# A change to a kernel

A Trainium2 kernel in raw Bass. Each change is traced through the code before it is run; then its result is given, and at the end why.

## The inputs

From the reference program:

~~~python
D_MODEL = 1024
BATCH = 1
SEQ = 256
DEPTH = 2
PLE_DIM = 256
N_NORMS = 6
EPS = 1e-6
D_RNN = 1024
N_RNN_BLOCKS = 16
RNN_BLOCK = D_RNN // N_RNN_BLOCKS
CONV_WIDTH = 4
LRU_C = 8.0
N_DIFF_HEADS = 8
DIFF_HEAD_DIM = 64
DIFF_V_DIM = 2 * DIFF_HEAD_DIM
D_QK = N_DIFF_HEADS * 2 * DIFF_HEAD_DIM
D_ATTN = N_DIFF_HEADS * DIFF_V_DIM
ROPE_THETA = 10000.0
Q_BLOCK = 128
D_FF = 3584
N_EXPERTS = 8
TOP_K = 2
N_DENSE_LAYERS = (DEPTH + 1) // 2
N_MOE_LAYERS = DEPTH // 2
D_IN = 2 * D_RNN + 2 * D_QK + D_ATTN + 2 * D_MODEL
SPLIT_POINTS = (D_RNN, 2 * D_RNN, 2 * D_RNN + D_QK, 2 * D_RNN + 2 * D_QK,
                2 * D_RNN + 2 * D_QK + D_ATTN, 2 * D_RNN + 2 * D_QK + D_ATTN + D_MODEL)
kernel_name = 'hybrid_rglru_diffattn_moe_block'
~~~

The reference program's inputs, by name, type and shape:

~~~text
x: float32 [1, 256, 1024]
p: float32 [2, 1, 256, 256]
positions: int32 [1, 256]
norm_g: float32 [2, 6, 1024]
w_in: float32 [2, 1024, 7168]
conv_w: float32 [2, 4, 1024]
conv_b: float32 [2, 1024]
lru_wa: float32 [2, 16, 64, 64]
lru_ba: float32 [2, 1024]
lru_wx: float32 [2, 16, 64, 64]
lru_bx: float32 [2, 1024]
lru_lam: float32 [2, 1024]
diff_lambda: float32 [2, 4, 64]
subln_g: float32 [2, 128]
w_proj_a: float32 [2, 1024, 1024]
w_proj_b: float32 [2, 1024, 1024]
w_out: float32 [2, 1024, 1024]
ffn_w_gate: float32 [1, 1024, 3584]
ffn_w_up: float32 [1, 1024, 3584]
ffn_w_down: float32 [1, 3584, 1024]
router_w: float32 [1, 1024, 8]
moe_w_gate: float32 [1, 8, 1024, 3584]
moe_w_up: float32 [1, 8, 1024, 3584]
moe_w_down: float32 [1, 8, 3584, 1024]
ple_w_proj: float32 [2, 256, 1024]
ple_w_gate: float32 [2, 1024, 1024]
~~~

## The kernel

This version passes the check below. Parts that the changes do not touch are left out, as marked.

~~~python
import math
from contextlib import ExitStack
import numpy as np
import concourse.bass as bass
from concourse import mybir
ALU = mybir.AluOpType
ACT = mybir.ActivationFunctionType
AX = mybir.AxisListType
F32 = mybir.dt.float32
F32R = mybir.dt.float32r
I32 = mybir.dt.int32
P = 128
D = 1024
SEQ = 256
DEPTH = 2
KT = D // P
BLK = SEQ // P
# ... lines 18 to 22 left out
HD = 64
# ... lines 24 to 33 left out
SPL = 3
# ... lines 35 to 37 left out
PP0 = MIX
FFN0 = PP0 + 1
GATE0 = FFN0 + FFN
BASE = (0, GATE0 + 4)
# ... lines 42 to 48 stand in the diff
SLOTS = MAX_JOBS * TOKENS
assert FFN % RAW == 0 and FFN % SPL == 0
def bass_hybrid_rglru_diffattn_moe(nc, x, p, positions, norm_g, w_in, conv_w, conv_b, lru_wa, lru_ba, lru_wx,
                                   lru_bx, lru_lam, diff_lambda, subln_g, w_proj_a, w_proj_b, w_out, ffn_w_gate,
                                   ffn_w_up, ffn_w_down, router_w, moe_w_gate, moe_w_up, moe_w_down, ple_w_proj,
                                   ple_w_gate, inv_freq, out):
    ctx = ExitStack()
    with ctx:
# ... lines 57 to 66 left out
        whi = [keep(f"whi{i}", [P, CH], F32R) for i in range(SPL)]
        wlo = [keep(f"wlo{i}", [P, CH], F32R) for i in range(SPL)]
        X = keep("X", [P, BLK, D])
        PF = keep("PF", [P, DEPTH, PKT, SEQ])
        IDENT = keep("IDENT", [P, P])
# ... lines 72 to 78 left out
        V1 = keep("V1", [P, 98])
        V2 = keep("V2", [P, P])
        SPLAM = keep("SPLAM", [P, DEPTH * KT])
        GSUB = keep("GSUB", [P, DEPTH])
        NLAM = keep("NLAM", [P, DEPTH])
# ... lines 84 to 89 left out
        SM = keep("SM", [P, 144])
# ... lines 91 to 98 left out
        KB = 1024
# ... lines 100 to 179 left out
        PT = at("PT", o_rt, [P, DEPTH * BLK, PLE])
        R1 = at("R1", o_rt + 4 * KB, [98, P])
        R2 = at("R2", o_rt + 5 * KB, [P, P])
        DL = at("DL", o_rt + 6 * KB, [P, DEPTH * 4, HD])
        POSI = at("POSI", o_gel, [P, SEQ], I32)
        POSF = at("POSF", o_gel + KB, [P, SEQ])
        TT = at("TT", o_gel + 2 * KB, [P, 4, SEQ])
        IFR = at("IFR", o_gel + 6 * KB, [P, 1])
# ... lines 188 to 197 left out
        B = [ctx.enter_context(nc.psum_tensor(f"bank{i}", [P, 512], F32)) for i in range(8)]
        def sem(name):
            return ctx.enter_context(nc.semaphore(name))
        s_w = [sem(f"s_w{i}") for i in range(RAW)]
        s_hi = sem("s_hi")
        s_lo = sem("s_lo")
# ... lines 204 to 209 stand in the diff
        s_bdz = sem("s_bdz")
        s_pool = sem("s_pool")
        s_ac = sem("s_ac")
        s_dc = sem("s_dc")
        s_tq = sem("s_tq")
        s_tb = sem("s_tb")
        s_tc = sem("s_tc")
        s_g = sem("s_g")
        s_gh = sem("s_gh")
        s_r0 = sem("s_r0")
        s_r1 = sem("s_r1")
        s_c0 = sem("s_c0")
        s_c1 = sem("s_c1")
        s_c2 = sem("s_c2")
# ... lines 224 to 350 left out
        def _(sp):
            def load(b, jobs, src, k):
                if isinstance(jobs, int) and b + FFN * jobs < RAW:
                    pass
                else:
                    sp.wait_ge(s_lo, 2 * (b - RAW + 1) + 2 * FFN * jobs)
                sp.dma_start(raw[b % RAW][:, :].rearrange("p (k n) -> p k n", k=k), src).then_inc(s_w[b % RAW], 16)
            def mixer(layer):
# ... lines 359 to 367 stand in the diff
                        sp.dma_start(RW[:, :, :], rows(router_w[0])).then_inc(s_ld2, 16)
                    col = GROUP[c // 4] * D + (c % 4) * 256
                    load(b + c, 0, wi[:, :, col:col + 256], 8)
                for n, w in enumerate((w_proj_a, w_proj_b)):
                    for c in range(4):
                        load(b + 28 + 4 * n + c, 0, rows(w[layer])[:, :, 256 * c:256 * c + 256], 8)
                quarters(b + 36, 0, w_out[layer])
            def quarters(b, jobs, w):
                for c in range(4):
                    kk = 4 * (c % 2)
                    load(b + c, jobs, rows(w)[:, kk:kk + 4, half(c // 2)], 4)
            def embed(b, layer):
                load(b, 0, rows(ple_w_proj[layer]), 2)
            def expert(jobs, e):
                wg, wu, wd = (w[0, bass.ds(e, 1)].rearrange("a (k p) n -> p (a k) n", p=P)
                              for w in (moe_w_gate, moe_w_up, moe_w_down))
                for f in range(7):
                    for n, w in enumerate((wg, wu)):
                        for h in range(2):
                            load(MOE0 + 4 * f + 2 * n + h, jobs, w[:, 4 * h:4 * h + 4, 512 * f:512 * f + 512], 4)
                for d in range(14):
# ... lines 389 to 396 stand in the diff
            for s in range(2):
                load(FFN0 + 2 * s, 0, gate[:, :, 256 * s:256 * s + 256], 8)
                load(FFN0 + 2 * s + 1, 0, up[:, :, 256 * s:256 * s + 256], 8)
            with sp.Fori(0, 2) as it:
                for s in range(2, 8):
                    for n, w in enumerate((gate, up)):
                        b = FFN0 + 2 * s + n
                        sp.wait_ge(s_lo, 2 * (b - RAW + 1) + 24 * it)
                        sp.dma_start(raw[b % RAW][:, :].rearrange("p (k n) -> p k n", k=8),
                                     w[:, :, bass.ds(it * 1536 + 256 * s, 256)]).then_inc(s_w[b % RAW], 16)
            for d in range(14):
                load(FFN0 + GU + d, 0, rows(ffn_w_down[0])[:, 2 * d:2 * d + 2, :], 2)
# ... lines 409 to 411 left out
            with sp.Fori(0, EXPERTS) as j:
                expert(j, j)
            sp.wait_ge(r_j, 1)
            jobs = sp.value_load(JINFO[0:1, 0:1], min_val=EXPERTS, max_val=MAX_JOBS)
            for extra in range(MAX_EXTRA):
                with sp.If(jobs > EXPERTS + extra):
                    e = sp.value_load(JINFO[0:1, 1 + extra:2 + extra], min_val=0, max_val=EXPERTS - 1)
                    expert(EXPERTS + extra, e)
            quarters(MOE0, jobs, ple_w_gate[1])
            for blk in range(BLK):
                for h in range(2):
                    sp.wait_ge(s_xn, xcount(5, blk, h))
                    sp.dma_start(out[0, P * blk:P * blk + P, half(h)], X[:, blk, half(h)]).then_inc(s_out, 16)
# ... lines 425 to 431 stand in the diff
            pool.memset(MASK[:, :], 0.0).then_inc(s_pool, 1)
            pool.memset(EPSC[:, :], EPS).then_inc(s_pool, 1)
            pool.memset(RIN[:, :, 0:3], 0.0).then_inc(s_pool, 1)
            pool.memset(JR[:, :, EXPERTS:], -1.0).then_inc(s_pool, 1)
            pool.memset(JC[:, :, EXPERTS:], 0.0).then_inc(s_pool, 1)
# ... lines 437 to 445 stand in the diff
            pool.affine_select(out=sw[:, :, 1, :], in_=sw[:, :, 1, :], compare_op=ALU.not_equal, fill=1.0, base=0,
                               pattern=[[-64, 2], [-1, 32]], channel_multiplier=1).then_inc(s_pool, 1)
            pool.affine_select(out=BEFORE[:, :], in_=BEFORE[:, :], compare_op=ALU.is_gt, fill=0.0, base=0,
                               pattern=[[1, P]], channel_multiplier=-1).then_inc(s_pool, 1)
            pool.affine_select(out=MASK[:, P:SEQ], in_=MASK[:, P:SEQ], compare_op=ALU.is_ge, fill=NEG, base=0,
                               pattern=[[-1, P]], channel_multiplier=1).then_inc(s_pool, 1)
            def gates(layer):
                for kind, w in enumerate((lru_wa, lru_wx)):
# ... lines 454 to 461 stand in the diff
            gain_row(GROW[0], 0, 1, s_g)
            pool.wait_ge(f_l, FT // 2)
            gain_row(GROW[1], 0, 3, s_g)
# ... lines 465 to 467 left out
            pool.memset(BD[:, :, :, :], 0.0).then_inc(s_bdz, 1)
            pool.memset(RIN[:, :, 0:3], 0.0).then_inc(s_bdz, 1)
            pool.wait_ge(s_bdz, 3)
# ... lines 471 to 477 left out
            pool.iota(TW[:, :, :, 0], [[P, BLK], [0, 2]], base=0, channel_multiplier=1,
# ... lines 479 to 526 left out
        def _(act):
            chain = [0]
            def link(ins):
                chain[0] += 1
                ins.then_inc(s_ac, 1)
                act.wait_ge(s_ac, chain[0])
            for s, n in ((m_s, 2), (m_y, 2)):
# ... lines 534 to 541 stand in the diff
                      lru_lam.rearrange("l (t p) -> (l t) p", p=P)):
                n = v.shape[0]
                load(R2[at_row:at_row + n, :], v, s_ld1)
                at_row += n
            def hi(b, jobs=0):
                act.wait_ge(s_w[b % RAW], 16 * (b // RAW + 1) + 16 * (FFN // RAW) * jobs)
                for e in range(2):
                    if not (isinstance(jobs, int) and b + FFN * jobs < SPL):
                        act.wait_ge(s_pe, 2 * (b - SPL) + e + 1 + 2 * FFN * jobs)
                    r = slice(HC * e, HC * e + HC)
                    nc.scalar.activation(whi[b % SPL][:, r], raw[b % RAW][:, r], ACT.Copy).then_inc(s_hi, 1)
            def gcol(layer, n, t):
                i = (layer * N_NORMS + n) * KT + t
                return V1[:, i:i + 1]
# ... lines 556 to 582 left out
            def square_x(m, b):
                for h in range(2):
# ... lines 585 to 588 left out
                    square(X[:, b, half(h)], ssx(b, h), s_xq)
# ... lines 590 to 594 left out
            def gained(m, b, h, dst, s):
# ... lines 596 to 598 left out
                for i in range(4):
                    t = 4 * h + i
                    ins = nc.scalar.activation(dst[:, t, P * b:P * b + P], bank[:, P * i:P * i + P], ACT.Copy,
                                               scale=gcol(layer, n, t))
# ... lines 603 to 631 stand in the diff
            def table(f):
                if tables[0]:
                    act.wait_ge(s_tb, tables[0])
                tables[0] += 1
# ... lines 636 to 640 left out
            def gate_functions(layer, j):
                for t in (2 * j, 2 * j + 1):
# ... lines 643 to 645 left out
                    link(nc.scalar.activation(T2[:, t, :], bank[:, 0:SEQ], ACT.Sigmoid, bias=V2[:, 80 + col:81 + col]))
                    nc.scalar.activation(IG[:, t, :], bank[:, SEQ:], ACT.Sigmoid, bias=V2[:, 96 + col:97 + col])
                    if layer == 0 and t == 0:
                        act.wait_ge(s_c2, 1)
                    ins = nc.scalar.activation(T2[:, t, :], T2[:, t, :], ACT.Tanh, scale=SPLAM[:, col:col + 1])
                    ins.then_inc(s_ga, 1)
            def mixer(layer):
# ... lines 653 to 659 stand in the diff
                        n = 8 * layer + i
                        if i >= 2:
                            act.wait_ge(s_qr, n - 1)
                        nc.scalar.activation(QT[:, i % 2, :, :], bank2(c % 3), ACT.Copy).then_inc(s_eva, 1)
                    elif 12 <= c < 16:
                        if c == 12:
                            act.wait_ge(s_rc, 6 * layer + 2)
                        for k in range(BLK):
                            ins = nc.scalar.activation(V[:, k, 256 * (c - 12):256 * (c - 11)],
                                                       B[c % 3][:, 256 * k:256 * k + 256], ACT.Copy,
# ... lines 670 to 674 left out
                    elif c == 22:
                        act.wait_ge(s_y, layer + 1)
                        nc.scalar.activation(YAH[:, :, :], GEL[:, :, :], ACT.Copy).then_inc(s_yh, 1)
# ... lines 678 to 683 left out
                    if c == 7:
                        nc.scalar.activation(T2[:, :, :], T2[:, :, :], ACT.Copy, bias=1.0).then_inc(s_den, 1)
                    if c in (12, 16):
# ... lines 687 to 689 left out
                        nc.scalar.activation(r, r, ACT.Copy, bias=-1.0, scale=2.0).then_inc(s_al, 1)
                    h = c - 14
                    if 0 <= h < HEADS:
# ... lines 693 to 695 left out
                        for m in range(2):
                            nc.scalar.activation(sc[:, P * m:P * m + P], sc[:, P * m:P * m + P], ACT.Exp,
                                                 bias=AMX[:, q, m:m + 1], scale=HD ** -0.5,
                                                 accum_out=ASUM[:, q, m:m + 1])
                        for m in range(2):
                            r = sc[:, SEQ * (m + 1):SEQ * (m + 2)]
                            ins = nc.scalar.activation(r, r, ACT.Exp, bias=AMX[:, q, 2 + m:3 + m], scale=HD ** -0.5,
# ... lines 703 to 710 left out
                    if 0 <= h < HEADS:
# ... lines 712 to 715 left out
                        nc.scalar.activation(WT[:, h % 2, :], B[6][:, 0:384], ACT.Copy).then_inc(s_wc, 1)
# ... lines 717 to 735 left out
                    if c in (29, 30):
                        g = c - 29
                        act.wait_ge(s_yf, 2 * layer + g + 1)
                        nc.scalar.activation(YBH[:, 4 * g:4 * g + 4, :], OALL[:, 4 * g:4 * g + 4, :],
                                             ACT.Copy).then_inc(s_ybh, 1)
                    if 32 <= c < 36:
                        i = c - 32
                        act.wait_ge(s_m, 4 * layer + i + 1)
                        nc.scalar.activation(pair(YAH, i), pair(SGB, i), ACT.Copy, scale=0.5).then_inc(s_mh, 1)
            def split_p(layer):
                nc.scalar.activation(PHI[:, :, :], PF[:, layer, :, :], ACT.Copy).then_inc(s_ph, 1)
            def embed(layer, b, h):
# ... lines 748 to 751 left out
                nc.scalar.activation(PP[layer][:, b, half(h)], B[PP_BANK[b][h]][:, :], ACT.Copy).then_inc(s_pp, 1)
# ... lines 753 to 786 left out
            def dense(s, b, it):
                for n in range(2):
                    nb = b + n + SPL
                    act.wait_ge(s_w[nb % RAW], 16 * (nb // RAW + 1) + 32 * it)
                    for e in range(2):
                        act.wait_ge(s_pe, 2 * (b + n) + e + 1 + 24 * it)
                        r = slice(HC * e, HC * e + HC)
                        nc.scalar.activation(whi[nb % SPL][:, r], raw[nb % RAW][:, r], ACT.Copy).then_inc(s_hi, 1)
# ... lines 795 to 798 left out
                nc.scalar.activation(FH[:, bass.ds(2 * s, 2), :] if not isinstance(s, int) else pair(FH, s),
                                     FA[:, q, :].rearrange("p (t s) -> p t s", t=2), ACT.Copy).then_inc(f_h, 1)
# ... lines 801 to 876 left out
            for n in range(4):
                if n == 3:
                    act.wait_ge(r_d, 1)
                    nc.scalar.activation(SM[:, 52:54], SM[:, 50:52], ACT.Exp).then_inc(r_e, 1)
                act.wait_ge(r_ht, n + 1)
                nc.scalar.activation(HTH[:, n // 2, half(n % 2)], HTOK[:, n // 2, half(n % 2)],
                                     ACT.Copy).then_inc(r_th, 1)
            for u in range(2):
                act.wait_ge(m_t0, 2 * u + 1)
                nc.scalar.activation(XGH[:, 4 * u:4 * u + 4, :], B[G_BANK[u]][:, :].rearrange("p (t s) -> p t s", t=4),
                                     ACT.Copy).then_inc(m_gh, 1)
# ... lines 888 to 891 left out
            with act.Fori(0, jobs) as j:
                nc.scalar.activation(JUNK[:, :], EPSC[:, :], ACT.Silu)
                for c in range(FFN):
# ... lines 895 to 906 left out
                    if c % 4 == 2 and 6 <= c <= 30:
                        f = (c - 6) // 4
                        act.wait_ge(m_t, 7 * j + f + 1)
                        nc.scalar.activation(ATH[:, 4 * f:4 * f + 4, :], B[6][:, :].rearrange("p (t s) -> p t s", t=4),
                                             ACT.Copy).then_inc(m_th, 1)
                    if c in TURN_X:
                        u = TURN_X.index(c)
                        act.wait_ge(m_g, 2 * j + u + 1)
                        nc.scalar.activation(XGH[:, 4 * u:4 * u + 4, :],
                                             B[7][:, :].rearrange("p (t s) -> p t s", t=4), ACT.Copy).then_inc(m_gh, 1)
# ... lines 917 to 947 left out
        def _(dve):
# ... lines 949 to 953 left out
            def link(ins):
                dve.wait_ge(s_dc, mark(ins))
# ... lines 956 to 960 left out
            def lo(b, jobs=0):
                for e in range(2):
                    lo_half(b, e, jobs)
            def lo_half(b, e, jobs=0):
                dve.wait_ge(s_hi, 2 * b + e + 1 + 2 * FFN * jobs)
                r = slice(HC * e, HC * e + HC)
                v.tensor_tensor(wlo[b % SPL][:, r], raw[b % RAW][:, r], whi[b % SPL][:, r].bitcast(F32),
                                ALU.subtract).then_inc(s_lo, 1)
            for s, n in ((f_g, 2), (f_a, 2), (m_a, 2), (m_tl, 1)):
                dve.sem_inc(s, n)
            def gcol(layer, n, t):
                i = (layer * N_NORMS + n) * KT + t
                return V1[:, i:i + 1]
            def rest(m, b, h):
# ... lines 975 to 977 left out
                for i in range(4):
                    t = 4 * h + i
                    ins = v.scalar_tensor_tensor(out=HL[:, t, P * b:P * b + P], in0=bank[:, P * i:P * i + P],
                                                 scalar=gcol(layer, n, t), in1=HH[:, t, P * b:P * b + P].bitcast(F32),
                                                 op0=ALU.mult, op1=ALU.subtract)
# ... lines 983 to 986 left out
            def bias_x(m, b):
                dve.wait_ge(s_xq, 4 * m + 2 * b + 1)
                v.tensor_scalar(stat(BX, b), ssx(b, 0), 1.0 / D, EPS, ALU.mult, ALU.add).then_inc(s_xb, 1)
            def inverse_x(m, b):
                dve.wait_ge(s_xs, 2 * m + b + 1)
                v.reciprocal(stat(RC, b), stat(DX, b)).then_inc(s_rc, 1)
# ... lines 993 to 1007 left out
            def add_z(n, b):
                dve.wait_ge(s_zs, 2 * n + b + 1)
                link(v.reciprocal(stat(RZ, b), stat(DZ, b)))
                for h in range(2):
                    dve.wait_ge(s_dc, last_g[h])
                    v.scalar_tensor_tensor(out=X[:, b, half(h)], in0=ZG[n][:, half(h)], scalar=stat(RZ, b),
                                           in1=X[:, b, half(h)], op0=ALU.mult, op1=ALU.add).then_inc(s_xn, 1)
            def scaled(dst, src):
                return v.tensor_tensor(dst, src, RINV[:, :].unsqueeze(1).to_broadcast([P, 2, SEQ]), ALU.mult)
            def convolve(layer, j):
# ... lines 1018 to 1024 stand in the diff
                        u = U[:, t, :]
                        r = RIN[:, t, tap:tap + SEQ]
                        if tap == 0:
                            col = 64 + layer * KT + t
                            ins = v.tensor_scalar(u, r, w, V2[:, col:col + 1], ALU.mult, ALU.add)
# ... lines 1030 to 1038 left out
            def recurrence_input(layer, i):
# ... lines 1040 to 1043 left out
                link(v.reciprocal(T2[:, i, :], T2[:, i, :]))
# ... lines 1045 to 1079 left out
            def difference(layer, h):
                n, q = HEADS * layer + h, h % 2
                dve.wait_ge(s_ex, n + 1)
                link(v.reciprocal(AR[:, q, :], ASUM[:, q, :]))
                odd = AR[:, q, :].rearrange("p (b m) -> p b m", m=2)[:, :, 1]
                v.tensor_scalar(odd, odd, NLAM[:, layer:layer + 1], None, ALU.mult)
# ... lines 1086 to 1093 left out
            def normalise_heads(layer, g):
                ms, o = (t[:, 4 * g:4 * g + 4, :] for t in (MSALL, OALL))
                dve.wait_ge(s_os, 2 * layer + g + 1)
                v.scalar_tensor_tensor(out=o, in0=o, scalar=GSUB[:, layer:layer + 1], in1=ms, op0=ALU.mult,
                                       op1=ALU.mult).then_inc(s_yf, 1)
            def split_heads(layer, g):
                dve.wait_ge(s_ybh, 2 * layer + g + 1)
# ... lines 1101 to 1138 stand in the diff
                        rotate(layer, c - 5)
                    if 16 <= c < 20:
                        if c == 16:
                            dve.wait_ge(s_bl, KT * (layer + 1))
# ... lines 1143 to 1162 left out
                    if c == 23:
                        dve.wait_ge(s_wt, HEADS * (layer + 1))
                        dve.wait_ge(s_yh, layer + 1)
                        v.tensor_tensor(YAL[:, :, :], GEL[:, :, :], YAH[:, :, :].bitcast(F32),
                                        ALU.subtract).then_inc(s_ya, 1)
# ... lines 1168 to 1173 left out
                    if 19 <= c < 27:
                        h = c - 19
                        dve.wait_ge(s_oe, HEADS * layer + h + 1)
                        v.reciprocal(MSALL[:, h, :], MSALL[:, h, :]).then_inc(s_or, 1)
# ... lines 1178 to 1181 left out
                    if 32 <= c < 36:
# ... lines 1183 to 1188 left out
                        v.scalar_tensor_tensor(out=pair(YAL, i), in0=pair(SGB, i), scalar=0.5,
                                               in1=pair(YAH, i).bitcast(F32), op0=ALU.mult,
                                               op1=ALU.subtract).then_inc(s_ml, 1)
            def split_p(layer):
                dve.wait_ge(s_ph, layer + 1)
                v.tensor_tensor(PLO[:, :, :], PF[:, layer, :, :], PHI[:, :, :].bitcast(F32),
                                ALU.subtract).then_inc(s_pl, 1)
            def embedded(layer, b, h):
                i = 4 * layer + order(2, b, h)
                dve.wait_ge(s_pp, 4 * layer + 4)
# ... lines 1199 to 1242 stand in the diff
            bias_z(0, 0)
            lo(MIX - 1)
            bias_z(0, 1)
            lo(PP0)
# ... lines 1247 to 1249 left out
            lo(FFN0)
# ... lines 1251 to 1256 left out
            lo(FFN0 + 1)
            for b in range(BLK):
                bias_x(1, b)
            for b in range(BLK):
                inverse_x(1, b)
            lo(FFN0 + 2)
            def dense(s, b, it):
                q = (b - FFN0) // 2 % 2
                fs, fa = (t[:, q, :].rearrange("p (t s) -> p t s", t=2) for t in (FS, FA))
                for n in range(2):
                    nb = b + n + SPL
                    for e in range(2):
                        dve.wait_ge(s_hi, 2 * nb + e + 1 + 24 * it)
                        r = slice(HC * e, HC * e + HC)
                        v.tensor_tensor(wlo[nb % SPL][:, r], raw[nb % RAW][:, r], whi[nb % SPL][:, r].bitcast(F32),
                                        ALU.subtract).then_inc(s_lo, 1)
# ... lines 1273 to 1284 left out
                v.tensor_tensor(FL[:, to, :], fa, FH[:, to, :].bitcast(F32), ALU.subtract).then_inc(f_l, 1)
# ... lines 1286 to 1290 left out
            for d in range(12):
                lo(FFN0 + GU + d + SPL)
# ... lines 1293 to 1382 left out
            v.tensor_tensor(SM[:, 50:52], SM[:, 50:52], STAT[:, 8 + 2 * RC:10 + 2 * RC], ALU.mult).then_inc(r_d, 1)
            def tokens_rest(n):
                dve.wait_ge(r_th, n + 1)
                r = (slice(None), n // 2, half(n % 2))
                v.tensor_tensor(HTL[r[0], r[1], r[2]], HTOK[r[0], r[1], r[2]], HTH[r[0], r[1], r[2]].bitcast(F32),
                                ALU.subtract).then_inc(r_tl, 1)
# ... lines 1389 to 1431 left out
            v.tensor_copy(JINFO[:, :], SM[:, 140:144]).then_inc(r_j, 1)
# ... lines 1433 to 1468 left out
            with dve.Fori(0, jobs) as j:
                for c in range(FFN):
# ... lines 1471 to 1485 left out
                    if c % 4 == 2 and 6 <= c <= 30:
                        f = (c - 6) // 4
                        dve.wait_ge(m_th, 7 * j + f + 1)
                        v.tensor_tensor(ATL[:, 4 * f:4 * f + 4, :], B[6][:, :].rearrange("p (t s) -> p t s", t=4),
                                        ATH[:, 4 * f:4 * f + 4, :].bitcast(F32), ALU.subtract).then_inc(m_tl, 1)
                    if c in TURN_X:
                        u = TURN_X.index(c)
                        dve.wait_ge(m_gh, 2 * j + 2 + u + 1)
                        v.tensor_tensor(XGL[:, 4 * u:4 * u + 4, :], B[7][:, :].rearrange("p (t s) -> p t s", t=4),
                                        XGH[:, 4 * u:4 * u + 4, :].bitcast(F32), ALU.subtract).then_inc(m_gl, 1)
# ... lines 1496 to 1537 left out
        def _(pe):
# ... lines 1539 to 1563 left out
            def chunk8_first(b, m, bank, jobs=0):
# ... lines 1565 to 1575 left out
                for k in range(KT):
                    if k % 4 == 0:
                        pe.wait_ge(s_hl, hcount(m, 1, k // 4))
                    for t in range(2):
                        cols = slice(256 * k + P * t, 256 * k + P * t + P)
                        ins = mm(out[t], whi[b % SPL][:, cols], HL[:, k, :], start=False, stop=k == KT - 1,
# ... lines 1582 to 1607 left out
            def tokens8_first(b, m, blk, h, bank, release, jobs, middle=None):
                x = slice(P * blk, P * blk + P)
                pe.wait_ge(s_hh, hcount(m, blk, h))
                for k in range(4):
                    if k % 2 == 0:
                        split(b, k // 2, jobs)
                    mm(B[bank][:, :], HH[:, 4 * h + k, x], whi[b % SPL][:, half(k)], start=k + h == 0, stop=False,
                       skip_group_check=True)
                    mm(B[bank][:, :], HH[:, 4 * h + k, x], wlo[b % SPL][:, half(k)], start=False, stop=False,
# ... lines 1617 to 1620 left out
                for k in range(4):
                    ins = mm(B[bank][:, :], HL[:, 4 * h + k, x], whi[b % SPL][:, half(k)], start=False,
# ... lines 1623 to 1626 left out
            def turn_x(m, b, h, free=None):
# ... lines 1628 to 1635 left out
                for i in range(4):
                    t = 4 * h + i
                    ins = nc.tensor.transpose(B[T_BANK[m][b][h]][:, P * i:P * i + P], X[:, b, P * t:P * t + P],
                                              IDENT[:, :])
                ins.then_inc(s_tp, 1)
            def idle_work(bank, n):
                for _ in range(n):
# ... lines 1643 to 1658 stand in the diff
                for layer in range(DEPTH):
                    for k in range(PKT):
                        for b in range(BLK):
                            ins = nc.tensor.transpose(B[4 + layer][:, SEQ * k + P * b:SEQ * k + P * b + P],
                                                      PT[:, BLK * layer + b, P * k:P * k + P], IDENT[:, :])
                    ins.then_inc(s_tq, 1)
# ... lines 1665 to 1696 left out
            def turn(layer, h):
# ... lines 1698 to 1702 left out
                for i, c in enumerate((0, SEQ, SEQ + P)):
                    ins = nc.tensor.transpose(B[6][:, P * i:P * i + P], sc[:, c:c + P], IDENT[:, :])
# ... lines 1705 to 1722 left out
            def mixer(layer):
                b = BASE[layer]
                for c in range(MIX - 4):
# ... lines 1726 to 1740 left out
                    elif c < 32:
                        if c == 28:
                            pe.wait_ge(s_ya, layer + 1)
                        chunk8(b + c, (YAH, YAL), bank)
# ... lines 1745 to 1750 stand in the diff
                        gate_products(layer, 2 * (c - 2))
                        gate_products(layer, 2 * (c - 2) + 1)
                    if 5 <= c < 13:
# ... lines 1754 to 1907 left out
            with pe.Fori(0, jobs) as j:
                for c in range(FFN):
# ... lines 1910 to 1913 left out
                    if c < GU:
                        f, part = c // 4, c % 4
                        bank = 2 * (f % 2) + part // 2
                        if part % 2 == 0:
                            pe.wait_ge(m_a if part else m_s, 7 * j + (f + 1 if f else 2))
# ... lines 1919 to 1974 left out
def kernel(**inputs):
# ... lines 1976 to 1982 left out
    given['inv_freq'] = _np.tile(freq.astype(_np.float32), 4).reshape(P, 1)
# ... lines 1984 to 1991 left out
~~~

## The check

Each version is built for the chip and then run in the instruction-level simulator with its race detector on. The run must end, and the outputs must be finite and agree with the reference within bounds. A version can fail by a data race, a semaphore race, a deadlock, NaN or inf, wrong values, a read of memory that it has not written, or a refusal by the build. The simulator fills memory that was never written with NaN and refuses most reads of bytes that still belong to an earlier tile. The race detector takes semaphore waits and drains, with what follows from them, as order. Queue order serves between TensorE's matmuls and transposes, except in the row-tile case below; on another engine it does not order a compute instruction's write after an earlier compute instruction's read, whatever the distance. It also counts as data races, when nothing orders them, two engines on one PSUM bank and 32-partition quadrant, reads included; two matmuls from different row tiles of one tiling mode into one bank and quadrant; and two Pool instructions in which different Q7 cores both read or both write the same 16 partitions, the cores being counted from each operand's start partition. A wait on an engine's compute instruction covers its earlier compute instructions. Most reads of SBUF or PSUM bytes last written under another tensor's name are refused, padding included.

## Change 1, to the kernel above

~~~diff
--- before.py
+++ after.py
@@ -42,7 +42,7 @@
 PLEP1 = BASE[1] + MIX
 MOE0 = PLEP1 + 1
 GROUP = (1, 2, 3, 4, 0, 5, 6)
-N_LD0, N_LD1, N_LD2 = 2, 7, 3
+N_LD0, N_LD1, N_LD2, N_LDG = 2, 5, 3, 2
 TURN_X = (31, 34)
 LISTED = 8
 LATE = 38
@@ -204,6 +204,10 @@
         s_pe = sem("s_pe")
         s_ld0 = sem("s_ld0")
         s_ld1 = sem("s_ld1")
+        s_ldg = sem("s_ldg")
+        s_id = sem("s_id")
+        s_k = sem("s_k")
+        s_c3 = sem("s_c3")
         s_ld2 = sem("s_ld2")
         s_ldx = [sem(f"s_ldx{b}") for b in range(BLK)]
         s_bd = sem("s_bd")
@@ -359,9 +363,7 @@
                 b = BASE[layer]
                 wi = rows(w_in[layer])
                 for c in range(28):
-                    if layer == 0 and c == 1:
-                        sp.wait_ge(s_ld1, 16 * N_LD1)
-                    if layer == 0 and c == 2:
+                    if layer == 0 and c == 3:
                         sp.dma_start(DL[:, :, :],
                                      diff_lambda.rearrange("l j d -> (l j) d").partition_broadcast(P)).then_inc(s_ld2, 16)
                         sp.dma_start(PT[:, :, :], p.rearrange("l b (k t) d -> t (l b k) d", t=P)).then_inc(s_ld2, 16)
@@ -389,8 +391,6 @@
                     load(MOE0 + GU + d, jobs, wd[:, 2 * d:2 * d + 2, :], 2)
             for blk in range(BLK):
                 sp.dma_start(X[:, blk, :], x[0, P * blk:P * blk + P, :]).then_inc(s_ldx[blk], 16)
-            sp.dma_start(POSI[:, :], positions.partition_broadcast(P)[:, 0, :]).then_inc(s_ld0, 16)
-            sp.dma_start(IFR[:, :], inv_freq).then_inc(s_ld0, 16)
             mixer(0)
             embed(PP0, 0)
             gate, up = rows(ffn_w_gate[0]), rows(ffn_w_up[0])
@@ -425,7 +425,10 @@
             sp.wait_ge(s_out, 64)
         @block.gpsimd
         def _(pool):
-            pool.memset(IDENT[:, :], 0.0).then_inc(s_pool, 1)
+            pool.memset(IDENT[:, :], 0.0).then_inc(s_id, 1)
+            pool.wait_ge(s_id, 1)
+            pool.affine_select(out=IDENT[:, :], in_=IDENT[:, :], compare_op=ALU.not_equal, fill=1.0, base=0,
+                               pattern=[[-1, P]], channel_multiplier=1).then_inc(s_id, 1)
             pool.memset(SWAP[:, :], 0.0).then_inc(s_pool, 1)
             pool.memset(ONES[:, :], 1.0).then_inc(s_pool, 1)
             pool.memset(BEFORE[:, :], 1.0).then_inc(s_pool, 1)
@@ -437,9 +440,7 @@
             pool.memset(BD[:, :, :, :], 0.0).then_inc(s_bdz, 1)
             pool.iota(IOTA[:, :], [[1, P]], base=0, channel_multiplier=0,
                       allow_small_or_imprecise_dtypes=True).then_inc(s_pool, 1)
-            pool.wait_ge(s_pool, 10)
-            pool.affine_select(out=IDENT[:, :], in_=IDENT[:, :], compare_op=ALU.not_equal, fill=1.0, base=0,
-                               pattern=[[-1, P]], channel_multiplier=1).then_inc(s_pool, 1)
+            pool.wait_ge(s_pool, 9)
             sw = SWAP[:, :].rearrange("p (g h j) -> p g h j", g=2, h=2)
             pool.affine_select(out=sw[:, :, 0, :], in_=sw[:, :, 0, :], compare_op=ALU.not_equal, fill=-1.0, base=-32,
                                pattern=[[-64, 2], [-1, 32]], channel_multiplier=1).then_inc(s_pool, 1)
@@ -454,8 +455,67 @@
                     pairs = w[layer].rearrange("(t h) c d -> h c t d", h=2)
                     for h in range(2):
                         pool.dma_start(BD[HD * h:HD * h + HD, kind, :, HD * h:HD * h + HD], pairs[h]).then_inc(s_bd, 16)
+            known = [0]
+            def link(ins):
+                known[0] += 1
+                ins.then_inc(s_k, 1)
+                pool.wait_ge(s_k, known[0])
+            g = nc.gpsimd
+            pool.wait_ge(s_ld0, 16 * N_LD0)
+            link(g.tensor_copy(POSF[:, :], POSI[:, :]))
+            link(g.tensor_scalar(TT[:, 0, :], POSF[:, :], IFR[:, 0:1], None, ALU.mult))
+            magic = 1.5 * 2.0 ** 23
+            link(g.tensor_scalar(TT[:, 1, :], TT[:, 0, :], 1.0 / (2 * math.pi), None, ALU.mult))
+            link(g.tensor_scalar(TT[:, 1, :], TT[:, 1, :], magic, None, ALU.add))
+            link(g.tensor_scalar(TT[:, 1, :], TT[:, 1, :], -magic, None, ALU.add))
+            c1 = 6.28125
+            c2 = math.floor((2 * math.pi - c1) * 2.0 ** 20) / 2.0 ** 20
+            c3 = 2 * math.pi - c1 - c2
+            for c in (c1, c2, c3):
+                link(g.tensor_scalar(TT[:, 2, :], TT[:, 1, :], -c, None, ALU.mult))
+                link(g.tensor_tensor(TT[:, 0, :], TT[:, 2, :], TT[:, 0, :], ALU.add))
+            link(g.tensor_scalar(TT[:, 0, :], TT[:, 0, :], 3.1415925, -3.1415925, ALU.min, ALU.max))
+            link(g.tensor_scalar(TT[:, 2, :], TT[:, 0, :], 0.0, 2.0, ALU.max, ALU.mult))
+            link(g.tensor_tensor(TT[:, 2, :], TT[:, 2, :], TT[:, 0, :], ALU.subtract))
+            g.tensor_scalar(TT[:, 1, :], TT[:, 2, :], -1.0, math.pi / 2, ALU.mult, ALU.add).then_inc(s_r0, 1)
             pool.wait_ge(s_bdz, 1)
             gates(0)
+            pool.wait_ge(s_tc, 2)
+            pool.wait_ge(s_ld2, 16 * N_LD2)
+            lam = V2[:, 112:128]
+            link(g.tensor_scalar(SM[:, 16:32], lam, 0.0, 2.0, ALU.max, ALU.mult))
+            link(g.tensor_tensor(SM[:, 16:32], lam, SM[:, 16:32], ALU.subtract))
+            link(g.tensor_scalar(SM[:, 32:48], lam, -1.0, 0.0, ALU.mult, ALU.max))
+            dl = DL[:, :, :].rearrange("p (a b) d -> p a b d", b=2)
+            link(g.tensor_tensor(TT[:, 3, :].rearrange("p (a d) -> p a d", a=4), dl[:, :, 0, :], dl[:, :, 1, :],
+                                 ALU.mult))
+            for n in (32, 16, 8, 4, 2, 1):
+                part = TT[:, 3, :].rearrange("p (a d) -> p a d", a=4)
+                ins = g.tensor_tensor(part[:, :, 0:n], part[:, :, 0:n], part[:, :, n:2 * n], ALU.add)
+                if n > 1:
+                    link(ins)
+            ins.then_inc(s_c0, 1)
+            pool.wait_ge(s_c1, 2)
+            for layer in range(DEPTH):
+                init = 0.8 - 0.6 * math.exp(-0.3 * layer)
+                link(g.tensor_tensor(NLAM[:, layer:layer + 1], SM[:, 65 + 2 * layer:66 + 2 * layer],
+                                     SM[:, 64 + 2 * layer:65 + 2 * layer], ALU.subtract))
+                link(g.tensor_scalar(NLAM[:, layer:layer + 1], NLAM[:, layer:layer + 1], -init, None, ALU.add))
+                link(g.tensor_scalar(GSUB[:, layer:layer + 1], V1[:, 96 + layer:97 + layer], 1.0 - init, None,
+                                     ALU.mult))
+            pool.wait_ge(s_c3, 1)
+            y, s1, s2, poly = SM[:, 0:16], SM[:, 72:88], SM[:, 88:104], SM[:, 104:120]
+            link(g.tensor_tensor(s1, s1, y, ALU.mult))
+            link(g.tensor_tensor(s2, s1, s1, ALU.mult))
+            link(g.tensor_scalar(poly, s2, 1.0 / 17, None, ALU.mult))
+            for n in (15, 13, 11, 9, 7, 5, 3):
+                link(g.tensor_scalar(poly, poly, 1.0 / n, None, ALU.add))
+                link(g.tensor_tensor(poly, poly, s2, ALU.mult))
+            link(g.tensor_scalar(poly, poly, 1.0, None, ALU.add))
+            link(g.tensor_tensor(poly, poly, s1, ALU.mult))
+            link(g.tensor_scalar(poly, poly, 2.0, None, ALU.mult))
+            link(g.tensor_tensor(poly, poly, SM[:, 32:48], ALU.add))
+            g.tensor_scalar(SPLAM[:, :], poly, 4.0, None, ALU.mult).then_inc(s_c2, 1)
             def gain_row(dst, layer, n, s):
                 pool.dma_start(dst[:, :], norm_g[layer, n:n + 1].partition_broadcast(P)[:, 0, :]).then_inc(s, 16)
             pool.wait_ge(s_yb, 2)
@@ -534,8 +594,10 @@
                 act.sem_inc(s, n)
             def load(dst, src, s):
                 act.dma_start(dst, src).then_inc(s, 16)
-            load(R1[0:96, :], norm_g.rearrange("l n (t p) -> (l n t) p", p=P), s_ld1)
-            load(R1[96:98, :], subln_g, s_ld1)
+            load(R1[0:96, :], norm_g.rearrange("l n (t p) -> (l n t) p", p=P), s_ldg)
+            load(R1[96:98, :], subln_g, s_ldg)
+            load(POSI[:, :], positions.partition_broadcast(P)[:, 0, :], s_ld0)
+            load(IFR[:, :], inv_freq, s_ld0)
             at_row = 0
             for v in (conv_w.rearrange("l j (t p) -> (l j t) p", p=P), conv_b.rearrange("l (t p) -> (l t) p", p=P),
                       lru_ba.rearrange("l (t p) -> (l t) p", p=P), lru_bx.rearrange("l (t p) -> (l t) p", p=P),
@@ -603,29 +665,31 @@
                 ins.then_inc(s, 1)
             def high(m, b, h):
                 gained(m, b, h, HH, s_hh)
+            act.wait_ge(s_tq, 1)
+            nc.scalar.activation(V1[:, :], B[3][:, 0:98], ACT.Copy).then_inc(s_tc, 1)
+            act.wait_ge(s_tc, 1)
+            for b in range(BLK):
+                high(0, b, 0)
+            hi(0)
+            for b in range(BLK):
+                high(0, b, 1)
+            hi(1)
+            act.wait_ge(s_tq, 2)
+            nc.scalar.activation(V2[:, :], B[3][:, 128:256], ACT.Copy).then_inc(s_tc, 1)
             for b in range(BLK):
                 square_x(0, b)
             for b in range(BLK):
                 root_x(0, b)
-            hi(0)
+            hi(2)
             act.wait_ge(s_r0, 1)
             nc.scalar.activation(SIN[:, :], TT[:, 0, :], ACT.Sin).then_inc(s_r1, 1)
             nc.scalar.activation(COS[:, :], TT[:, 1, :], ACT.Sin).then_inc(s_r1, 1)
-            act.wait_ge(s_tq, 1)
-            nc.scalar.activation(V1[:, :], B[3][:, 0:98], ACT.Copy).then_inc(s_tc, 1)
-            nc.scalar.activation(V2[:, :], B[3][:, 128:256], ACT.Copy).then_inc(s_tc, 1)
-            act.wait_ge(s_tc, 2)
-            for h in range(2):
-                for b in range(BLK):
-                    high(0, b, h)
-            for b in range(1, SPL):
-                hi(b)
             def constants():
                 act.wait_ge(s_c0, 1)
                 nc.scalar.activation(SM[:, 0:16], SM[:, 16:32], ACT.Exp).then_inc(s_c1, 1)
-                nc.scalar.activation(SM[:, 64:68], SM[:, 68:72], ACT.Exp).then_inc(s_c1, 1)
+                nc.scalar.activation(SM[:, 64:68], TT[:, 3, :].rearrange("p (a d) -> p a d", a=4)[:, :, 0], ACT.Exp).then_inc(s_c1, 1)
                 for n in range(2):
-                    act.wait_ge(s_tq, 2 + n)
+                    act.wait_ge(s_tq, 3 + n)
                     nc.scalar.activation(PF[:, n, :, :], B[4 + n][:, :].rearrange("p (t s) -> p t s", t=2),
                                          ACT.Copy).then_inc(s_tc, 1)
             tables = [0]
@@ -653,7 +717,7 @@
                 b = BASE[layer]
                 for c in range(MIX - 4):
                     hi(b + c + SPL)
-                    if c == 1 and layer == 0:
+                    if c == 0 and layer == 0:
                         constants()
                     if 4 <= c < 12:
                         i = c - 4
@@ -1018,7 +1082,7 @@
                 link(scaled(RIN[:, 2 * j:2 * j + 2, 3:], bank2(j % 3)))
                 dve.sem_inc(s_evd, 1)
                 if j == 0:
-                    dve.wait_ge(s_bdz if layer else s_pool, 3 if layer else 15)
+                    dve.wait_ge(s_bdz if layer else s_pool, 3 if layer else 13)
                 for tap in range(4):
                     for t in (2 * j, 2 * j + 1):
                         w = V2[:, (layer * 4 + tap) * KT + t:(layer * 4 + tap) * KT + t + 1]
@@ -1101,38 +1165,26 @@
                 r = lambda t: t[:, 4 * g:4 * g + 4, :]
                 v.tensor_tensor(r(YBL), r(OALL), r(YBH).bitcast(F32), ALU.subtract).then_inc(s_yb, 1)
             def constants():
-                dve.wait_ge(s_c1, 2)
-                for layer in range(DEPTH):
-                    init = 0.8 - 0.6 * math.exp(-0.3 * layer)
-                    link(v.tensor_tensor(NLAM[:, layer:layer + 1], SM[:, 65 + 2 * layer:66 + 2 * layer],
-                                         SM[:, 64 + 2 * layer:65 + 2 * layer], ALU.subtract))
-                    v.tensor_scalar(NLAM[:, layer:layer + 1], NLAM[:, layer:layer + 1], -init, None, ALU.add)
-                    v.tensor_scalar(GSUB[:, layer:layer + 1], V1[:, 96 + layer:97 + layer], 1.0 - init, None, ALU.mult)
-                y, s1, s2, poly = SM[:, 0:16], SM[:, 72:88], SM[:, 88:104], SM[:, 104:120]
-                link(v.tensor_scalar(s1, y, 2.0, None, ALU.add))
-                link(v.reciprocal(s1, s1))
-                link(v.tensor_tensor(s1, s1, y, ALU.mult))
-                link(v.tensor_tensor(s2, s1, s1, ALU.mult))
-                link(v.tensor_scalar(poly, s2, 1.0 / 17, None, ALU.mult))
-                for n in (15, 13, 11, 9, 7, 5, 3):
-                    link(v.scalar_tensor_tensor(out=poly, in0=poly, scalar=1.0 / n, in1=s2, op0=ALU.add, op1=ALU.mult))
-                link(v.scalar_tensor_tensor(out=poly, in0=poly, scalar=1.0, in1=s1, op0=ALU.add, op1=ALU.mult))
-                link(v.scalar_tensor_tensor(out=poly, in0=poly, scalar=2.0, in1=SM[:, 32:48], op0=ALU.mult, op1=ALU.add))
-                v.tensor_scalar(SPLAM[:, :], poly, 4.0, None, ALU.mult).then_inc(s_c2, 1)
+                dve.wait_ge(s_c1, 1)
+                s1 = SM[:, 72:88]
+                link(v.tensor_scalar(s1, SM[:, 0:16], 2.0, None, ALU.add))
+                v.reciprocal(s1, s1).then_inc(s_c3, 1)
             def mixer(layer):
                 b = BASE[layer]
                 for c in range(MIX - 4):
                     if c == 6:
                         input_gates(layer)
                     lo(b + c + SPL)
+                    if c == 0 and layer == 0:
+                        constants()
                     if c == 0:
                         inverse_row(2 * layer + 1, 3)
+                        if layer == 0:
+                            dve.wait_ge(s_tc, 2)
                     if c < 4:
                         if c == 1 and layer == 0:
                             dve.wait_ge(s_r1, 2)
                         convolve(layer, c)
-                    if c == 1 and layer == 0:
-                        constants()
                     if c == 4:
                         tables_scaled(layer)
                     if 5 <= c < 13:
@@ -1199,44 +1251,17 @@
                 dve.wait_ge(s_pg, i)
                 z = Z[layer][:, b, half(h)]
                 v.tensor_tensor(z, z, PP[layer][:, b, half(h)], ALU.mult).then_inc(s_zp, 1)
-            dve.wait_ge(s_ld0, 16 * N_LD0)
-            link(v.tensor_copy(POSF[:, :], POSI[:, :]))
-            link(v.tensor_scalar(TT[:, 0, :], POSF[:, :], IFR[:, 0:1], None, ALU.mult))
-            magic = 1.5 * 2.0 ** 23
-            link(v.tensor_scalar(TT[:, 1, :], TT[:, 0, :], 1.0 / (2 * math.pi), None, ALU.mult))
-            link(v.tensor_scalar(TT[:, 1, :], TT[:, 1, :], magic, None, ALU.add))
-            link(v.tensor_scalar(TT[:, 1, :], TT[:, 1, :], -magic, None, ALU.add))
-            c1 = 6.28125
-            c2 = math.floor((2 * math.pi - c1) * 2.0 ** 20) / 2.0 ** 20
-            c3 = 2 * math.pi - c1 - c2
-            for c in (c1, c2, c3):
-                link(v.scalar_tensor_tensor(out=TT[:, 0, :], in0=TT[:, 1, :], scalar=-c, in1=TT[:, 0, :],
-                                            op0=ALU.mult, op1=ALU.add))
-            link(v.tensor_scalar(TT[:, 0, :], TT[:, 0, :], 3.1415925, -3.1415925, ALU.min, ALU.max))
-            link(v.scalar_tensor_tensor(out=TT[:, 2, :], in0=TT[:, 0, :], scalar=-1.0, in1=TT[:, 0, :],
-                                        op0=ALU.mult, op1=ALU.max))
-            v.tensor_scalar(TT[:, 1, :], TT[:, 2, :], -1.0, math.pi / 2, ALU.mult, ALU.add).then_inc(s_r0, 1)
-            for b in range(BLK):
-                bias_x(0, b)
-            for b in range(BLK):
-                inverse_x(0, b)
             lo(0)
-            dve.wait_ge(s_tc, 2)
+            dve.wait_ge(s_tc, 1)
             for h in range(2):
                 for b in range(BLK):
                     rest(0, b, h)
-            for b in range(1, SPL):
-                lo(b)
-            dve.wait_ge(s_tc, 2)
-            dve.wait_ge(s_ld2, 16 * N_LD2)
-            lam = V2[:, 112:128]
-            v.scalar_tensor_tensor(out=SM[:, 16:32], in0=lam, scalar=-1.0, in1=lam, op0=ALU.mult, op1=ALU.min)
-            v.tensor_scalar(SM[:, 32:48], lam, -1.0, 0.0, ALU.mult, ALU.max)
-            dl = DL[:, :, :].rearrange("p (a b) d -> p a b d", b=2)
-            link(v.tensor_tensor(TT[:, 3, :].rearrange("p (a d) -> p a d", a=4), dl[:, :, 0, :], dl[:, :, 1, :],
-                                 ALU.mult))
-            v.tensor_reduce(SM[:, 68:72], TT[:, 3, :].rearrange("p (a d) -> p a d", a=4), AX.X,
-                            ALU.add).then_inc(s_c0, 1)
+            lo(1)
+            for b in range(BLK):
+                bias_x(0, b)
+            for b in range(BLK):
+                inverse_x(0, b)
+            lo(2)
             mixer(0)
             split_p(0)
             gain_z(0, 0, 0)
@@ -1643,16 +1668,20 @@
                     mm(B[bank][:, 0:SEQ], ONES[:, :], COS[:, :], start=True, stop=True)
             def inverse_row(m, bank):
                 pe.wait_ge(s_rc, 2 * m + 2)
+                if m == 0:
+                    pe.wait_ge(s_tc, 2)
                 for b in range(BLK):
                     ins = nc.tensor.transpose(B[bank][:, P * b:P * b + P], stat(RC, b).to_broadcast([P, P]),
                                               IDENT[:, :])
                 ins.then_inc(s_rt, 1)
-            pe.wait_ge(s_pool, 15)
+            pe.wait_ge(s_id, 2)
             for h in range(2):
                 for b in range(BLK):
                     turn_x(0, b, h)
+            pe.wait_ge(s_ldg, 16 * N_LDG)
+            nc.tensor.transpose(B[3][:, 0:98], R1[:, :], IDENT[0:98, 0:98]).then_inc(s_tq, 1)
             pe.wait_ge(s_ld1, 16 * N_LD1)
-            nc.tensor.transpose(B[3][:, 0:98], R1[:, :], IDENT[0:98, 0:98])
+            pe.wait_ge(s_tc, 1)
             nc.tensor.transpose(B[3][:, 128:256], R2[:, :], IDENT[:, :]).then_inc(s_tq, 1)
             def turn_p():
                 pe.wait_ge(s_ld2, 16 * N_LD2)
@@ -1745,6 +1774,8 @@
                     else:
                         ready = lambda k: pe.wait_ge(s_yb, 2 * layer + k // 4 + 1) if k % 4 == 0 else None
                         chunk8(b + c, (YBH, YBL), bank, ready if c == 32 else None)
+                    if c == 0 and layer == 0:
+                        pe.wait_ge(s_pool, 13)
                     if c == 1 and layer == 0:
                         turn_p()
                     if 2 <= c < 6:
~~~

### Trace

1. Hunks in order.
 - Constants: `N_LD1` 7 to 5, new `N_LDG` 2.
 - Four new semaphores: `s_ldg`, `s_id`, `s_k`, `s_c3`.
 - SP: the `s_ld1` wait goes; the `DL`/`PT`/`RW` loads move from `c == 2` to `c == 3`; the `POSI` and `IFR` loads leave SP.
 - Pool: `IDENT` is built first under `s_id`; the middle `s_pool` wait becomes 9; the angle arithmetic on `TT`, the lambda arithmetic and the `SPLAM` polynomial arrive.
 - ACT: `R1` loads count on `s_ldg`; `POSI`/`IFR` loads arrive; the start-up is reordered; `constants()` moves to `c == 0`, reads `TT[:, 3]`, and waits `s_tq` 3 and 4.
 - DVE: the convolution waits for 13; the arithmetic leaves except an add and a reciprocal; the start-up is reordered.
 - PE: waits on `s_id`, `s_ldg`, `s_tc`; two `s_tq` increments; `s_pool` 13 after chunk 0.

2. Counts. The memsets left on `s_pool` are SWAP, ONES, BEFORE, MASK, EPSC, RIN, JR, JC, which is 8; the iota makes 9. The selects are SWAP twice, BEFORE, MASK, giving 13. `s_id` reaches 2. `s_ld1` serves conv_w, conv_b, lru_ba, lru_bx, lru_lam: 5 loads. `s_ldg` has 2 and `s_ld0` has 2. `s_tq` gets R1=1, R2=2, `turn_p`=3 and 4, matching `3 + n`. `s_tc` keeps V1=1, V2=2, PF=3 and 4. All agree with the printed waits.

3. Bank 3. PE writes columns 0:98, and ACT copies them after `s_tq` 1. Could the R2 transpose collide with that copy? `pe.wait_ge(s_tc, 1)` stands before it. ACT reads 128:256 after `s_tq` 2. The next writer, `inverse_row` with `m == 0`, waits `s_tc` 2, so both reads are finished. No two engines meet there.

4. Start-up cycle. PE: turns of X after `s_id` 2, R1, then `s_tc` 1, R2. ACT: V1, `high(0,b,0)`, `hi(0)`, `high(0,b,1)`, `hi(1)`, then `s_tq` 2. DVE: `lo(0)` needs `hi(0)`; `rest` for h=0 and h=1 needs the high parts, which ACT issues without DVE; `lo(1)`; then the statistics from `square_x` and `root_x`; `lo(2)`. `root_x` needs `bias_x`, which DVE reaches after `lo(1)`, and ACT has issued `hi(1)`. ACT then waits `s_r0` from Pool, which needs only `s_ld0`. The first hi chunks wait on no `s_pe`. The order of high parts stays (h,b) = 00, 01, 10, 11, as in `rest`. No cycle.

5. First mixer trip. ACT at c=0: `hi(3)` waits `s_pe` 1 and 2, that is, chunk 0. Then `constants()` waits `s_c0`. Pool gives it after `s_tc` 2 and `s_ld2` 48; SP issues those loads after chunks 0 to 2 and before the load of chunk 3, so no later chunk is needed. ACT next waits `s_tq` 3, which PE gives in `turn_p` at c=1. Does chunk 1 need anything from ACT after `hi(3)`? Its hi and lo were made at start-up, and PE at c=0, apart from start-up work, waits only for Pool's 13. DVE at c=0: `lo(3)` follows `hi(3)`; then `s_c1` 1; then `s_c3`. Pool waits `s_c1` 2, then `s_c3`. ACT's `s_c2` wait comes later, in `gate_functions`. The chain ends. A middle trip such as c=5 adds no wait here, and the last c meets none of the new lines.

6. Pool arithmetic. `link` waits after each instruction, so reads of previous results are ordered, and the write-after-read cases too; the Trainium skill warns that consecutive Pool instructions are no barrier between its cores, and these waits answer it. The two unlinked ends are the `TT[:, 1]` write, which Pool does not touch again, and the n=1 add, after which Pool waits `s_c1` 2, itself behind `s_c0`. All operands are in SBUF and start at partition 0. The `[P,1]` scalar `IFR` is fp32 like the angles.

7. Values. 2·max(x,0) − x is |x|; lam − 2·max(lam,0) is −|lam|. The three reduction steps add −c·k in the same order. The halving adds run 32, 16, 8, 4, 2, 1 over d=64; the halves are disjoint, and element 0 of each of 4 groups holds the sum. The Exp reads `[:, :, 0]`, shape [P,4], into `SM[:, 64:68]`. The polynomial does (poly + 1/n)·s2 for the same n, then +1, ·s1, ·2, + `SM[:, 32:48]`, ·4. It equals the removed lines up to rounding.

8. Dropped waits. ACT no longer waits `s_tc` 2. Does it read V2 without order after its own copy? `act.wait_ge(s_c0, 1)` comes first, and Pool reached that after `s_tc` 2. V1 has `act.wait_ge(s_tc, 1)`. DVE reads V2 in `convolve` after its new `s_tc` 2 wait. NLAM and GSUB are now Pool's, with readers on DVE: Pool links them before `s_c2`, ACT waits on it in `gate_functions` for layer 0, and later ACT signals such as `s_ex` and `s_os` carry it to DVE. Closed by transitivity.

9. Aliased bytes. `TT` shares `o_gel` with the space of POSI and IFR: POSI 0–1 KiB, POSF 1–2, TT 2–6, IFR at 6; disjoint. ACT's Exp on `TT[:, 3]` is the late reader. A later GEL write there comes after `s_c1` to Pool and `s_c2` back to ACT. DL at `o_rt` + 6 KiB was DVE's to read and is now Pool's; that read precedes `s_c0`, hence `s_c1`, which DVE awaits at c=0. R2 ends at 5.5 KiB, so the DL load needs no wait on it, and the removed SP wait protected nothing printed.

10. ONES, SWAP and the rest. PE now learns of them after chunk 0; rotation and gate products come later. The calls of `idle_work` are left out, so an early ONES read cannot be settled. DVE still waits for 13 before the taps read RIN's left margin.

11. Weighing. Counts, banks, order and arithmetic close. The riskiest new access is ACT's Exp of `TT[:, 3]` under bytes shared with GEL; against the GEL write it is closed by `pool.wait_ge(s_c1, 2)` and ACT's `s_c2` wait. The remaining doubt sits in unseen lines. The forecast is a pass.

Verdict before the run: it passes the check (chance of passing: 82 in 100).

### Result

The version passed the check. It also gave the right result on a Trainium2 chip.

## Why change 1 passed

A near version was refused by the build:

~~~text
AssertionError: tensor_tensor on nc.gpsimd: max with in0 dt.float32, in1 dt.float32 and out dt.float32 has no Pool-engine datapath: with a floating-point out the Pool engine runs only pow, or add, subtract and mult on floating-point inputs (neuron-cc: NCC_IBIR766 "the Pool engine only supports pow/add/subtract/mult for float TensorTensor", or NCC_IXCG966 / NCC_IXCG083 when in0 is a 32- or 64-bit integer); use nc.vector.tensor_tensor
  line 2020, in kernel: bass_hybrid_rglru_diffattn_moe(nc, *args)
  line 426, in bass_hybrid_rglru_diffattn_moe: @block.gpsimd
  line 479, in _: link(g.tensor_tensor(TT[:, 2, :], TT[:, 2, :], TT[:, 0, :], ALU.max))
~~~

From that version to this one:

~~~diff
--- before.py
+++ after.py
@@ -476,6 +476,6 @@
                 link(g.tensor_tensor(TT[:, 0, :], TT[:, 2, :], TT[:, 0, :], ALU.add))
             link(g.tensor_scalar(TT[:, 0, :], TT[:, 0, :], 3.1415925, -3.1415925, ALU.min, ALU.max))
-            link(g.tensor_scalar(TT[:, 2, :], TT[:, 0, :], -1.0, None, ALU.mult))
-            link(g.tensor_tensor(TT[:, 2, :], TT[:, 2, :], TT[:, 0, :], ALU.max))
+            link(g.tensor_scalar(TT[:, 2, :], TT[:, 0, :], 0.0, 2.0, ALU.max, ALU.mult))
+            link(g.tensor_tensor(TT[:, 2, :], TT[:, 2, :], TT[:, 0, :], ALU.subtract))
             g.tensor_scalar(TT[:, 1, :], TT[:, 2, :], -1.0, math.pi / 2, ALU.mult, ALU.add).then_inc(s_r0, 1)
             pool.wait_ge(s_bdz, 1)
@@ -484,7 +484,7 @@
             pool.wait_ge(s_ld2, 16 * N_LD2)
             lam = V2[:, 112:128]
-            link(g.tensor_scalar(SM[:, 16:32], lam, -1.0, None, ALU.mult))
-            link(g.tensor_scalar(SM[:, 32:48], SM[:, 16:32], 0.0, None, ALU.max))
-            link(g.tensor_tensor(SM[:, 16:32], SM[:, 16:32], lam, ALU.min))
+            link(g.tensor_scalar(SM[:, 16:32], lam, 0.0, 2.0, ALU.max, ALU.mult))
+            link(g.tensor_tensor(SM[:, 16:32], lam, SM[:, 16:32], ALU.subtract))
+            link(g.tensor_scalar(SM[:, 32:48], lam, -1.0, 0.0, ALU.mult, ALU.max))
             dl = DL[:, :, :].rearrange("p (a b) d -> p a b d", b=2)
             link(g.tensor_tensor(TT[:, 3, :].rearrange("p (a d) -> p a d", a=4), dl[:, :, 0, :], dl[:, :, 1, :],
~~~

The place where this most easily breaks is operator legality: the change moves angle and lambda arithmetic to Pool. The near version took the absolute value of `TT[:, 0, :]` with `link(g.tensor_tensor(TT[:, 2, :], TT[:, 2, :], TT[:, 0, :], ALU.max))`. The message names that line. It also states the rule: with a floating-point output, a Pool `tensor_tensor` runs only pow, or add, subtract and mult. The rule comes from the message.

In this version `tensor_scalar(..., 0.0, 2.0, ALU.max, ALU.mult)` forms 2·max(x,0), and a `tensor_tensor` with `ALU.subtract` takes x away, which gives |x|. The two-tensor operator is now in the list. The max against a constant stands in `tensor_scalar`, which the message does not restrict and which this version runs.

The lambda lines had a two-tensor `ALU.min` that the same rule covers. It stands after the named line, so no run shows its own refusal (not run alone). Here lam − 2·max(lam,0) gives −|lam|.

Order between the Pool steps comes from `link`, which waits on `s_k` after each linked instruction. The Trainium skill's GPSIMD page says that consecutive Pool instructions are no barrier between cores, and a completion wait is.

The trace in hindsight. The forecast was right. Step 7 came nearest to deciding it: it proved the absolute-value identities that the legal operators rest on. Step 6 checked memory, start partition and scalar dtype but never the ALU operators that Pool accepts, so the main risk was not closed.

Step 6 is false in "The two unlinked ends": the moved arithmetic has three, the `TT[:, 1]` write on `s_r0`, the n=1 add on `s_c0` and the `SPLAM` write on `s_c2`.

Step 3 (caller and bank of `inverse_row`), step 5 ("waits only for Pool's 13"), step 8 (where `gate_functions` is called) and step 9 (the later GEL write) rest partly on left-out lines. The pass settles the doubt of step 10 about an early ONES read for the simulator's run.

To carry over. When floating-point elementwise work moves from the Vector engine to Pool, check every two-tensor operator against what Pool runs (pow, add, subtract, mult), and then check that any rewritten max or min gives the same values.
